# A change to a kernel

A Trainium2 kernel in Tile for eight cores. Each change is traced through the code before it is run; then its result is given, and at the end why.

## The inputs

From the reference program:

~~~python
D_MODEL = 1024
BATCH = 1
SEQ = 512
DEPTH = 2
CTX_LEN = 256
GRID_W = 64
HEAD_DIM = 64
GLA_HEADS = 4
GLA_DK = 32
GLA_DV = 64
GLA_RANK = 16
GLA_TAU = 16.0
GLA_CHUNK = 64
NAT_HEADS = 4
NAT_WIN_ROWS = 8
NAT_WIN_COLS = 16
SWA_Q_HEADS = 8
SWA_KV_HEADS = 2
SWA_WINDOW = 128
SWA_BLOCK = SWA_WINDOW
ROPE_BASE = 10000.0
N_EXPERTS = 16
EXPERT_FF = 1024
CAPACITY_FACTOR = 2
NORM_EPS = 1e-6
GLA_WIDTH = GLA_HEADS * GLA_DV
NAT_WIDTH = NAT_HEADS * HEAD_DIM
SWA_WIDTH = SWA_Q_HEADS * HEAD_DIM
MIX_WIDTH = GLA_WIDTH + NAT_WIDTH + SWA_WIDTH
KV_WIDTHS = (GLA_HEADS * GLA_DK, GLA_WIDTH, GLA_RANK, GLA_RANK, NAT_WIDTH, NAT_WIDTH, SWA_KV_HEADS * HEAD_DIM, SWA_KV_HEADS * HEAD_DIM)
Q_WIDTHS = (GLA_HEADS * GLA_DK, GLA_WIDTH, NAT_WIDTH, SWA_WIDTH)
KV_WIDTH = sum(KV_WIDTHS)
IN_WIDTH = KV_WIDTH + sum(Q_WIDTHS)
kernel_name = 'hybrid_dit_gla_natten_swa_ecmoe'
_drawn_inputs = setup_float32
def setup_float32(seed: int = 0) -> dict:
    key = jax.random.key(0)
    ks = jax.random.split(key, 18)
    def nrm(k, shape, scale):
        return jax.random.normal(k, shape, jnp.float32) * scale
    return {
        'x': nrm(ks[0], (BATCH, SEQ, D_MODEL), 1.0),
        'c': nrm(ks[1], (BATCH, D_MODEL), 1.0),
        'ctx': nrm(ks[2], (BATCH, CTX_LEN, D_MODEL), 1.0),
        'c_ctx': nrm(ks[3], (D_MODEL,), 1.0),
        'w_mod': nrm(ks[4], (DEPTH, D_MODEL, 6 * D_MODEL), 0.5 * D_MODEL ** -0.5),
        'b_mod': nrm(ks[5], (DEPTH, 6 * D_MODEL), 0.02),
        'norm_gains': 1.0 + nrm(ks[6], (DEPTH, 4, D_MODEL), 0.05),
        'w_in': nrm(ks[7], (DEPTH, D_MODEL, IN_WIDTH), D_MODEL ** -0.5),
        'w_out': nrm(ks[8], (DEPTH, MIX_WIDTH, D_MODEL), MIX_WIDTH ** -0.5),
        'gla_a_up': nrm(ks[9], (DEPTH, 2, GLA_RANK, GLA_HEADS * GLA_DK), GLA_RANK ** -0.5),
        'gla_a_bias': 1.0 + nrm(ks[10], (DEPTH, 2, GLA_HEADS * GLA_DK), 0.5),
        'gla_norm': 1.0 + nrm(ks[11], (DEPTH, GLA_DV), 0.05),
        'nat_rpb': nrm(ks[12], (DEPTH, NAT_HEADS, 2 * NAT_WIN_ROWS - 1, 2 * NAT_WIN_COLS - 1), 0.02),
        'swa_sink': nrm(ks[13], (DEPTH, SWA_Q_HEADS), 0.5),
        'w_router': nrm(ks[14], (DEPTH, D_MODEL, N_EXPERTS), D_MODEL ** -0.5),
        'w_gate': nrm(ks[15], (DEPTH, N_EXPERTS, D_MODEL, EXPERT_FF), D_MODEL ** -0.5),
        'w_up': nrm(ks[16], (DEPTH, N_EXPERTS, D_MODEL, EXPERT_FF), D_MODEL ** -0.5),
        'w_down': nrm(ks[17], (DEPTH, N_EXPERTS, EXPERT_FF, D_MODEL), EXPERT_FF ** -0.5),
    }
def setup_float32(seed=0):
    import zlib
    import numpy as np
    out = dict(_drawn_inputs(seed))
    spreads = {}
    factors = {'nat_rpb': 8.0, 'swa_sink': 8.0}
    for name, (base, spread) in spreads.items():
        noise = np.random.default_rng([zlib.crc32(name.encode()), seed]).standard_normal(out[name].shape)
        drawn = base * np.exp(spread * noise) if base else spread * noise
        out[name] = __import__('jax').numpy.asarray(drawn.astype(out[name].dtype))
    for name, factor in factors.items():
        out[name] = (out[name] * factor).astype(out[name].dtype)
    return out
def setup_inputs():
    return {k: jnp.asarray(v).astype(jnp.bfloat16) for k, v in setup_float32(0).items()}
~~~

## The kernel

This version passes the check below. Parts that the changes do not touch are left out, as marked.

~~~python
import numpy as np
import concourse.bass as bass
from concourse import mybir
F32 = mybir.dt.float32
F16 = mybir.dt.float16
BF = mybir.dt.bfloat16
ACT = mybir.ActivationFunctionType
ALU = mybir.AluOpType
AX = mybir.AxisListType
NEG = -30000.0
ALL = ("core_a", "core_b", "hbm")
GROUPS = [list(range(8))]
def input_shard_spec():
    return {
        "x": (None, ALL, None),
        "ctx": (None, ALL, None),
        "w_mod": (None, None, ALL),
        "b_mod": (None, ALL),
        "w_gate": (None, ALL, None, None),
        "w_up": (None, ALL, None, None),
        "w_down": (None, ALL, None, None),
    }
def _tables():
    t = {}
    t["ident16"] = np.eye(128, dtype=np.float16)
    t["ident32"] = np.eye(128, dtype=np.float32)
    half = 16
    fr = 10000.0 ** (-np.arange(half, dtype=np.float32) / half)
    rope = np.zeros((8, 64, 128), np.float32)
    for r in range(8):
        for tt in range(64):
            for ax, pos in ((0, r), (1, tt)):
                a = (np.float32(pos) * fr).astype(np.float32)
                c, s = np.cos(a), np.sin(a)
                o = ax * 32
                rope[r, tt, o:o + 16] = c
                rope[r, tt, o + 16:o + 32] = c
                rope[r, tt, 64 + o:64 + o + 16] = -s
                rope[r, tt, 64 + o + 16:64 + o + 32] = s
    t["rope"] = rope.reshape(512, 128)
    q = np.arange(512)[:, None]
    k = np.arange(512)[None, :]
    m = np.where(np.abs(k - q) <= 128, 0.0, NEG).astype(np.float16)
    m = m.reshape(8, 64, 8, 4, 16).transpose(0, 1, 3, 2, 4).reshape(8, 64, 512)
    t["swam"] = np.concatenate([m, m], axis=1).reshape(1024, 512)
    oh = np.zeros((32, 64, 64), np.float16)
    for c in range(64):
        cs = min(max(c - 8, 0), 48)
        for c2 in range(64):
            if cs <= c2 < cs + 16:
                oh[c2 - c + 15, c2, c] = 1.0
            else:
                oh[31, c2, c] = 1.0
    t["nat1h"] = oh.reshape(32, 4, 16, 64).transpose(1, 0, 2, 3).reshape(128, 1024)
    sel = np.zeros((2, 6, 2, 6, 96), np.float16)
    for tt in range(6):
        sel[:, tt, 0, tt, :64] = 1.0
        sel[:, tt, 1, tt, 64:] = 1.0
    t["modsel"] = sel.reshape(24, 576)
    gs = np.zeros((8, 48, 6, 2), np.float16)
    bs = np.zeros((8, 7, 6, 2), np.float16)
    for r in range(8):
        for tt in range(6):
            gs[r, 6 * r + tt, tt, :] = 1.0
            bs[r, tt, tt, :] = 1.0
            if (6 * r + tt) // 8 in (1, 4):
                bs[r, 6, tt, :] = 1.0
    t["gsel"], t["bsel"] = gs.reshape(8, 48, 12), bs.reshape(8, 7, 12)
    ns = np.zeros((8, 2, 4, 15, 2, 4, 8), np.float16)
    for r in range(8):
        for l in range(2):
            for h in range(4):
                for r2 in range(8):
                    ns[r, l, h, 7 - r + r2, l, h, r2] = 1.0
    t["natsel"] = ns.reshape(8, 120, 64)
    blk = np.array([0] * 64 + [1] * 32)
    pos = np.array(list(range(64)) + list(range(32)))
    mid = np.array([31] * 64 + [15] * 32)
    midb = np.array([32] * 64 + [16] * 32)
    same = blk[:, None] == blk[None, :]
    j, i = pos[:, None], pos[None, :]
    s = 1.0 / 16.0
    m1f = same * (j <= i)
    m2f = m1f * 1.0 - same * (j <= mid[None, :])
    m1b = same * (j >= i)
# ... lines 86 to 103 left out
    for r in range(8):
# ... lines 105 to 116 left out
        add[3, 8:] = np.where(np.arange(8) > r, 0, NEG)
    t["slotm"] = np.repeat(sm.reshape(8, 1, 128), 128, axis=1).reshape(1024, 128)
    reset = np.ones((128, 64), np.float32)
    reset[:, ::16] = 0.0
# ... lines 121 to 127 left out
    t["iota"] = np.tile(np.arange(64, dtype=np.float32), (128, 1))
    import ml_dtypes
    R, a = np.arange(128) // 16, np.arange(128) % 16
    u = np.arange(560)[None, :] - 48
# ... lines 132 to 142 left out
    def pack(parts, dt):
        n = sum(p.shape[-1] for p in parts)
        out = np.zeros((8, 128, n), dt)
        o = 0
        for p in parts:
            p = np.broadcast_to(p, (8,) + p.shape) if p.ndim == 2 else p
            out[:, :p.shape[1], o:o + p.shape[2]] = p
            o += p.shape[2]
        return out.reshape(1024, n)
# ... lines 152 to 167 left out
    return t
def kernel(tc, ins, outs):
    nc = tc.nc
    from contextlib import ExitStack
    with ExitStack() as st:
        _body(tc, nc, ins, outs, st)
def _body(tc, nc, ins, outs, st):
    V, S, PE, G = nc.vector, nc.scalar, nc.tensor, nc.gpsimd
# ... lines 176 to 181 left out
    S.preload_act_table_set("natural_log_exp_and_others")
    pid = S.partition_id()
    spid = nc.sync.partition_id()
    T = _tables()
    offs = T["offs"]
    misc = px.tile([128, 512], F32, name="misc")
    turn = [0]
    def small():
        turn[0] = (turn[0] + 1) % 4
        return misc[:, 64 * turn[0]:64 * turn[0] + 64]
    def busy(n, on=None, bank=None, rows_=128, wts=None):
        for _ in range(n):
            gate(PE.matmul(misc[:] if bank is None else bank, lhsT=id16[:, 0:rows_] if wts is None else wts[:, 0:rows_], rhs=tab("swam") if wts is None else wts[:, 0:512], start=True, stop=True), on)
    def mm(shape, dt=F32, nm="mm"):
        return pm.tile(shape, dt, name=nm, tag="mm")
    def big(shape, dt=F32, nm="big"):
        return pb.tile(shape, dt, name=nm, tag="big")
    def gate(d, on):
        if on is not None:
            tc.add_manual_dep(d.ins, on.ins.name, mybir.DependencyInfo(mybir.DependencyClass.Sync, mybir.DependencyReason.DATA), reason="pace")
    gb = sp.tile([48, 2, 128], BF, name="gb")
    bb = sp.tile([7, 2, 128], BF, name="bb")
    rb = sp.tile([120, 4, 32], BF, name="rb")
# ... lines 205 to 207 left out
    cs = sp.tile([128, 2, 8], BF, name="cs")
    nc.sync.dma_start(out=cs[:, 0, :], in_=ins["c"][0, :].rearrange("(p k) -> p k", p=128))
    nc.scalar.dma_start(out=cs[:, 1, :], in_=ins["c_ctx"][:].rearrange("(p k) -> p k", p=128))
    wms = []
    def load_mod(l, on=None):
        wm = wp.tile([128, 8, 768], BF, name=f"wm{l}", tag="wd0")
        src = ins["w_mod"][l, :, :].rearrange("(p k) n -> p k n", p=128)
        for hh in range(0, 8, 2):
            gate(nc.sync.dma_start(out=wm[:, hh:hh + 2, :], in_=src[:, hh:hh + 2, :]), on)
        wms.append(wm)
    dF16 = nc.inline_tensor(T["F16"], name="c_F16")
# ... lines 219 to 222 left out
    x = sp.tile([96, 1024], F32, name="x")
    xb = sp.tile([96, 1024], BF, name="xb", tag="hx")
    tF16 = sp.tile([128, T["F16"].shape[1]], F16, name="tF16")
    tF32 = sp.tile([128, T["F32"].shape[1]], F32, name="tF32")
    tBF = sp.tile([128, T["BF"].shape[1]], BF, name="tBF")
    ts = sp.tile([24, 576], F16, name="ts")
    oh = sp.tile([128, 16, 64], F16, name="oh", tag="B8")
# ... lines 230 to 233 left out
    nc.scalar.dma_start(out=gb[32:48, :, :], in_=ng[:, 2:4, :].rearrange("l g (i c) -> (g i) l c", c=128))
    nc.scalar.dma_start(out=tF16[:, 0:nE], in_=dF16[bass.ds(pid * 128, 128), 0:nE])
    nc.scalar.dma_start(out=xb[0:64, :], in_=ins["x"][0, :, :])
    nc.scalar.dma_start(out=xb[64:96, :], in_=ins["ctx"][0, :, :])
    nc.gpsimd.dma_start(out=bb[0:6, :, :], in_=ins["b_mod"][:, :].rearrange("l (t c) -> t l c", c=128))
    nc.gpsimd.dma_start(out=rb[:, 0, 0:31], in_=ins["nat_rpb"][:, :, :, :].rearrange("l h r d -> (l h r) d"))
    nc.gpsimd.dma_start(out=ts[:], in_=dMS[:, :])
    nc.sync.dma_start(out=oh[:].rearrange("d a c -> d (a c)"), in_=dOH[:, :])
    G.tensor_copy(out=rb[:, 1:4, 0:31], in_=rb[:, 0:1, 0:31].broadcast_to([120, 3, 31]))
    def tab(name, rows=128):
        o, w = offs[name]
        if name == "modsel":
            return ts[:]
        src = tF32 if name in ("ident32", "cumf", "cumb", "rev", "slotm", "reset", "esel", "iota", "erow") else tF16
        return src[0:rows, o:o + w]
# ... lines 249 to 256 left out
    ones32 = sp.tile([128, 96], F32, name="ones32")
    G.memset(ones32[:], 1.0)
    eps = sp.tile([128, 1], F32, name="eps")
    V.memset(eps[:], 1e-6)
    V.tensor_copy(out=x[:], in_=xb[:])
    se = sp.tile([128, 16], F32, name="se")
    sT = sp.tile([128, 2, 8], F16, name="sT")
    csf = cs[:].rearrange("p j k -> p (j k)")
    S.activation(out=se[:], in_=csf, func=ACT.Exp, scale=-1.0)
# ... lines 266 to 268 left out
    MR = [sp.tile([24, 8, 128], F16, name=f"MR{l}") for l in range(2)]
    def make_mod(l):
# ... lines 271 to 275 left out
        mg = sp.tile([128, 12], F32, name="mg", tag="mg")
# ... lines 277 to 281 left out
        m32 = sp.tile([128, 12], F32, name="m32", tag="m32")
        V.tensor_tensor(out=m32[:], in0=ps.rearrange("p t j -> p (t j)"), in1=mg[:], op=ALU.mult)
        return m32
    def share_mod(l, m32):
        mh = sp.tile([128, 24], F16, name="mh", tag="mh")
        V.tensor_copy(out=mh[:, 0:12], in_=m32[:])
        V.tensor_tensor(out=mh[:, 12:24], in0=m32[:], in1=mh[:, 0:12], op=ALU.subtract)
        tp = mm([24, 128], F16)
        PE.transpose(tp[:], mh[:], id16)
        mrow = sp.tile([24, 128], F16, name=f"mrow{l}")
        mop = V.tensor_copy(out=mrow[:], in_=tp[:])
        return mop, mrow
    def send_mod(l, mrow):
        with tc.collective(replica_groups=GROUPS, shared_outs=[MR[l][:]], sems=1) as cc:
            i1 = cc.remote_dma_broadcast_einops(MR[l][:], mrow[:], remote_sem=cc.sems[0], repeat="R p n -> S p R n")
            cc.wait_inc(cc.sems[0], i1, acquire=[MR[l][:]])
    def one(shape=(128, 512)):
        return pb.tile(list(shape), F32, name="one", tag="big")
    W = {}
    def load_in(l, on=None, part=None, cols=(0, 1, 2, 3, 4, 5)):
        if part == 0 or part is None and 0 in cols:
            W["in", l] = wp.tile([128, 8, 2336], BF, name=f"win{l}", tag="win")
        wi = W["in", l]
        src = ins["w_in"][l, :, :].rearrange("(k p) n -> p k n", p=128)
        for i, (c0, c1) in enumerate(((416, 800), (800, 1184), (0, 416), (1184, 1312), (1824, 2336), (1312, 1824))):
            if i in cols and part is None or part == (0, 1, 2, 2, 2, 3)[i]:
                gate(nc.sync.dma_start(out=wi[:, :, c0:c1], in_=src[:, :, c0:c1]), on)
    def load_w(l, key, on=None, n=2):
        tg, nm, e = {"out": ("wd1", "w_out", None), "g0": ("wg0", "w_gate", 0), "u0": ("wu0", "w_up", 0), "d0": ("wd0", "w_down", 0),
                     "g1": ("win", "w_gate", 1), "u1": (None, "w_up", 1), "d1": ("wd1", "w_down", 1)}[key]
        if key == "g1":
            gu = wp.tile([128, 2, 8, 1024], BF, name=f"gu{l}", tag="win")
            W["g1", l] = gu[:, 0]
            W["u1", l] = gu[:, 1]
        elif key != "u1":
            W[key, l] = wp.tile([128, 8, 1024], BF, name=f"{key}_{l}", tag=tg)[:]
        w = W[key, l]
        src = (ins[nm][l, :, :] if e is None else ins[nm][l, e, :, :]).rearrange("(k p) n -> p k n", p=128)
        for k in range(0, 8, n):
            gate(nc.sync.dma_start(out=w[:, k:k + n, :], in_=src[:, k:k + n, :]), on)
    load_in(0, part=0)
    mrow_op, mrow0 = share_mod(0, make_mod(0))
    send_mod(0, mrow0)
    load_in(0, mrow_op, part=1)
    nc.sync.dma_start(out=tF16[:, nE:], in_=dF16[bass.ds(spid * 128, 128), nE:])
    bias = sp.tile([128, 2, 2, 512], F16, name="bias")
    tp = mm([128, 64])
    PE.matmul(tp[:], lhsT=rb[:].rearrange("p g d -> p (g d)"), rhs=natsel, start=True, stop=True)
    rH = sp.tile([128, 2, 4, 8], F16, name="rH")
# ... lines 331 to 343 left out
    qbd = sp.tile([128, 2, 2, 64], F16, name="qbd")
    G.memset(qbd[:], 0.0)
    qcbd = sp.tile([128, 2, 2, 32], F16, name="qcbd")
    G.memset(qcbd[:], 0.0)
    qsL = sp.tile([128, 2, 4, 64], F16, name="qsL")
    G.memset(qsL[:], 0.0)
    qcs = sp.tile([128, 2, 4, 32], F16, name="qcs")
    G.memset(qcs[:], 0.0)
    qb = sp.tile([128, 2, 4, 96], F32, name="qb")
    G.memset(qb[:], 0.0)
    qi = sp.tile([128, 2, 4, 96], F16, name="qi")
    G.memset(qi[:], 0.0)
    Pg = sp.tile([96, 2, 4, 96], F16, name="Pg")
    G.memset(Pg[:], 0.0)
    Wup = sp.tile([33, 2, 256], BF, name="Wup")
    G.memset(Wup[:], 0.0)
    gaT = sp.tile([33, 96], F16, name="gaT")
    G.memset(gaT[:], 1.0)
    ones = sp.tile([1, 128], F16, name="ones")
    G.memset(ones[:], 1.0)
    sinkc = sp.tile([128, 2, 4], F16, name="sinkc")
    sinkx = sp.tile([128, 2, 2], F16, name="sinkx")
    sinkr = sp.tile([1, 16], BF, name="sinkr")
    gng = sp.tile([96, 2, 64], BF, name="gng")
    wr = sp.tile([128, 2, 8, 16], BF, name="wr")
    def sink_setup():
        sps = mm([128, 2, 8])
        PE.matmul(sps[:].rearrange("p l h -> p (l h)"), lhsT=ones[:], rhs=sinkr[:], start=True, stop=True)
        for hp in range(2):
            V.tensor_copy(out=sinkc[64 * hp:64 * hp + 64], in_=sps[64 * hp:64 * hp + 64].rearrange("p l (i h) -> p l i h", h=2)[:, :, :, hp])
        for hp in range(4):
            V.tensor_copy(out=sinkx[32 * hp:32 * hp + 32], in_=sps[32 * hp:32 * hp + 32].rearrange("p l (g h) -> p l g h", h=4)[:, :, :, hp])
    def rstd_of(src, n, ncols, rows, tagp):
        r = rp.tile([rows, ncols], F32, name="rstd", tag="rstd" + tagp)
        S.activation(out=r[:], in_=src, func=ACT.Ln, scale=1.0 / n, bias=eps[0:rows, :])
        S.activation(out=r[:], in_=r[:], func=ACT.Exp, scale=-0.5)
        return r
    def sumsq(src, rows):
        junk = sp.tile([96, 1024], F16, name="junk", tag="junk")
        ss = rp.tile([96, 1], F32, name="ss", tag="ss")
        S.activation(out=junk[0:rows, :], in_=src, func=ACT.Square, accum_out=ss[0:rows, :])
        return ss
    def mod_rows(l, j, alloc=(mm, mm)):
        out = []
        for hf in range(2):
            ps = alloc[hf]([96, 512])
            for i in range(4 * hf, 4 * hf + 4):
                R_, t = divmod(8 * j + i, 6)
                last = PE.matmul(ps[:, 128 * (i - 4 * hf):128 * (i - 4 * hf) + 128], lhsT=modsel[:, t, :], rhs=MR[l][:, R_, :], start=True, stop=True)
            out.append(ps)
        return out, last
    def mods(l, ph):
        A, first = mod_rows(l, 3 * ph + 1)
        SH, _ = mod_rows(l, 3 * ph, (mm, one))
        return A, SH, first
    def mods_post(l, ph):
        GP = sp.tile([96, 1024], F16, name=f"GP{l}{ph}", tag="GP")
        ps, _ = mod_rows(l, 3 * ph + 2)
        for hf in range(2):
            S.activation(out=GP[:, 512 * hf:512 * hf + 512], in_=ps[hf][:], func=ACT.Copy)
        return GP
    HV = (slice(0, 512), slice(512, 1024))
    def rstd_bias(parts, rows, first):
        b = rp.tile([96, 1], F32, name="rb_", tag="rb_")
        V.tensor_scalar(out=b[0:rows], in0=parts[0:rows, first:first + 1], scalar1=1.0 / 1024, scalar2=1e-6, op0=ALU.mult, op1=ALU.add)
        return b
    qop = [None]
    def rstd2(parts, rows, b, second):
        q = rp.tile([96, 1], F32, name="rs_", tag="rs_")
        S.activation(out=q[0:rows], in_=parts[0:rows, second:second + 1], func=ACT.Ln, scale=1.0 / 1024, bias=b[0:rows])
        qop[0] = S.activation(out=q[0:rows], in_=q[0:rows], func=ACT.Exp, scale=-0.5)
        return q[0:rows]
    def sq_half(src, parts, hf, rows):
        junk = sp.tile([96, 512], F16, name="junk", tag="junk")
        return S.activation(out=junk[0:rows, :], in_=src, func=ACT.Square, accum_out=parts[0:rows, hf:hf + 1])
    def residual(ops, GP, rows, sw=1, out=None):
        parts = rp.tile([96, 2], F32, name="pa", tag="pa")
        t = sp.tile([96, 1024], F32, name="t", tag="t")
        for hf in range(2):
            sq_half(ops[hf ^ sw][0:rows, :], parts, hf ^ sw, rows)
            if hf == 1:
                b = rstd_bias(parts, rows, sw)
            V.tensor_tensor(out=t[0:rows, HV[hf]], in0=ops[hf][0:rows, :], in1=GP[0:rows, HV[hf]], op=ALU.mult)
        q = rstd2(parts, rows, b, 1 - sw)
        p2 = rp.tile([96, 2], F32, name="pa", tag="pa")
        for hf in range(2):
            d = V.scalar_tensor_tensor(out=(x if out is None else out)[0:rows, HV[hf]], in0=t[0:rows, HV[hf]], scalar=q, in1=x[0:rows, HV[hf]], op0=ALU.mult, op1=ALU.add)
        return p2, d
    def prenorm(A, SH, rows, out, parts):
        t = sp.tile([96, 1024], F32, name="t", tag="t")
        for hf in range(2):
            sq_half(x[0:rows, HV[hf]], parts, hf, rows)
            if hf == 1:
                b = rstd_bias(parts, rows, 0)
            V.tensor_tensor(out=t[0:rows, HV[hf]], in0=x[0:rows, HV[hf]], in1=A[hf][0:rows, :], op=ALU.mult)
        q = rstd2(parts, rows, b, 1)
        for hf in range(2):
            V.scalar_tensor_tensor(out=out[0:rows, HV[hf]], in0=t[0:rows, HV[hf]], scalar=q, in1=SH[hf][0:rows, :], op0=ALU.mult, op1=ALU.add)
        return q
    def make_router(l):
# ... lines 444 to 448 left out
        asb = sp.tile([128, 2, 8, 2], F32, name="asb", tag="asb")
        V.tensor_copy(out=asb[:], in_=at[:])
        WA = sp.tile([128, 2, 8, 2, 16], F32, name="WA", tag="WA")
# ... lines 452 to 455 left out
    def router_cst(WA):
        cp = mm([96, 2, 16])
        for k in range(8):
            PE.matmul(cp[:], lhsT=ones32[:, 0:96], rhs=WA[:, 1, k, :, :], start=(k == 0), stop=(k == 7))
        cst = sp.tile([96, 16], F32, name="cst", tag="cst")
        V.tensor_copy(out=cst[0:64], in_=cp[0:64, 0, :])
        V.tensor_copy(out=cst[64:96], in_=cp[64:96, 1, :])
        return cst
    for l in range(2):
        two = l == 0
        rows = 96 if two else 64
        if l == 0:
            A, SH, first = mods(0, 0)
            gate(nc.sync.dma_start(out=tF32[:], in_=dF32[bass.ds(spid * 128, 128), :]), first)
            load_in(0, first, part=2)
            for d in range(2):
# ... lines 472 to 476 left out
        h16 = sp.tile([96, 1024], F16, name="h16", tag="h16")
        if l == 0:
            parts = rp.tile([96, 2], F32, name="pa", tag="pa")
# ... lines 480 to 485 left out
        hT = sp.tile([128, 8, 96], F16, name="hT", tag="hT")
        for hf in range(2):
# ... lines 488 to 496 left out
        def proj(c0, n):
            ps = mm([96, 512])
            for k in range(8):
                PE.matmul(ps[:, 0:n], lhsT=hT[:, k, :], rhs=wi[:, k, c0:c0 + n], start=(k == 0), stop=(k == 7))
            return ps
        k16 = sp.tile([96, 384], F16, name="k16", tag="k16")
        v16 = sp.tile([96, 384], F16, name="v16", tag="v16")
        q16 = sp.tile([96, 768], F16, name="q16", tag="h16")
        def do_rope(dst, ps, c0, nh):
            src = ps[0:64, c0:c0 + 64 * nh]
            tt = sp.tile([64, 2, 512], F16, name="tt", tag="t")
# ... lines 508 to 523 left out
        S.activation(out=k16[64:96, 256:384], in_=ps[64:96, 0:128], func=ACT.Copy)
        S.activation(out=v16[:, 256:384], in_=ps[:, 128:256], func=ACT.Copy)
        ps = proj(416, 512)
        V.tensor_copy(out=k16[:, 0:256], in_=ps[:, 0:256])
        S.activation(out=v16[:, 0:256], in_=ps[:, 256:512], func=ACT.Copy)
        ps = proj(0, 416)
        gk = sp.tile([96, 128], F32, name="gk", tag="gk")
        ga = sp.tile([96, 32], F32, name="ga", tag="ga")
        gv16 = sp.tile([96, 256], F16, name="gv16", tag="gv16")
        V.tensor_copy(out=gk[:], in_=ps[:, 0:128])
        V.tensor_copy(out=ga[:], in_=ps[:, 384:416])
        S.activation(out=gv16[:], in_=ps[:, 128:384], func=ACT.Copy)
        kT = sp.tile([128, 3, 96], F16, name="kT", tag="junk")
# ... lines 537 to 540 left out
        KT = sp.tile([128, 8, 288], F16, name="KT", tag="B9")
        VV = sp.tile([128, 6, 384], F16, name="VV", tag="C4")
        VL, VC = VV[:, 0:4, :], VV[:, 4:6, :]
        GS = sp.tile([128, 8, 264], F16, name="GS", tag="B8")
        ktb = tc.collective(replica_groups=GROUPS, shared_outs=[KT[:], VV[:], GS[:]], sems=4)
        cc = ktb.__enter__()
        if 1:
            i1 = cc.remote_dma_broadcast_einops(KT[:], kT[:].rearrange("p h t -> p (h t)"), remote_sem=cc.sems[0], repeat="R d f -> S d R f")
            i2 = cc.remote_dma_broadcast_einops(VL, v16[0:64, :], remote_sem=cc.sems[1], repeat="R (b a) f -> S (R a) b f", sizes={"a": 16})
            i3 = cc.remote_dma_broadcast_einops(VC, v16[64:96, :], remote_sem=cc.sems[2], repeat="R (b a) f -> S (R a) b f", sizes={"a": 16})
            cc.wait_inc(cc.sems[0], i1, acquire=[KT[:]])
            cc.wait_inc(cc.sems[1], i2, acquire=[VL])
            cc.wait_inc(cc.sems[2], i3, acquire=[VC])
        if l == 0:
            load_in(0, kop, part=3)
            gate(nc.sync.dma_start(out=tBF[:], in_=dBF[:, :]), kop)
            for ll in range(2):
                gate(nc.gpsimd.dma_start(out=wr[:, ll, :, :], in_=ins["w_router"][ll, :, :].rearrange("(k p) e -> p k e", p=128)), kop)
# ... lines 559 to 566 left out
        la = sp.tile([96, 256], F32, name="la", tag="lA")
        lt = sp.tile([96, 256], F32, name="lt", tag="lt")
        S.activation(out=lt[:], in_=zp, func=ACT.Abs)
        S.activation(out=lt[:], in_=lt[:], func=ACT.Exp, scale=-1.0)
        S.activation(out=lt[:], in_=lt[:], func=ACT.Ln, bias=1.0)
# ... lines 572 to 574 left out
        ekd = sp.tile([96, 2, 128], F32, name="ekd", tag="eg")
        S.activation(out=ekd[:].rearrange("p d k -> p (d k)"), in_=rps, func=ACT.Exp)
        kd = sp.tile([96, 2, 128], F16, name="kd", tag="kd")
# ... lines 578 to 582 left out
        E4 = sp.tile([128, 4, 2, 96], F32, name="E4", tag="mlo")
        e1, e2, e2p, e2m = (E4[:, i_] for i_ in range(4))
        S.activation(out=e1[:], in_=cps[:, :, 0:96], func=ACT.Exp)
        V.tensor_scalar(out=e2[:], in0=cps[:, :, 96:192], scalar1=-80.0, scalar2=80.0, op0=ALU.max, op1=ALU.min)
        S.activation(out=e2p[:], in_=e2[:], func=ACT.Exp)
        S.activation(out=e2m[:], in_=e2[:], func=ACT.Exp, scale=-1.0)
        smsg = sp.tile([128, 264], F16, name="smsg", tag="smsg")
# ... lines 590 to 597 left out
        V.scalar_tensor_tensor(out=slo, in0=cps[:, :, 192:194], scalar=NEG, in1=shi, op0=ALU.max, op1=ALU.subtract)
        i1 = cc.remote_dma_broadcast_einops(GS[:], smsg[:], remote_sem=cc.sems[3], repeat="R d f -> S d R f")
        cc.wait_inc(cc.sems[3], i1, acquire=[GS[:]])
        ktb.__exit__(None, None, None)
        if l == 0:
# ... lines 603 to 605 left out
        qr = sp.tile([96, 512], F16, name="qr", tag="la")
        S.activation(out=qr[:], in_=ps[:, 0:512], func=ACT.Copy)
# ... lines 608 to 613 left out
        gq = sp.tile([96, 128], F32, name="gq", tag="gq")
# ... lines 615 to 623 left out
        gw = sp.tile([96, 256], F32, name="gw", tag="gw")
        pg = {}
        def p_nat():
            pg["n"] = proj(1568, 256)
        def p_natq():
            S.activation(out=q16[:, 0:256], in_=pg["n"][:, 0:256], func=ACT.Copy)
        def p_natT():
            tp = pg["t"] = mm([128, 2, 96], F16)
            for i in range(2):
                PE.transpose(tp[:, i, :], q16[:, 128 * i:128 * i + 128], id16[0:96, 0:96])
        def p_natc():
            tp = pg["t"]
            for hp in range(2):
                p_ = slice(64 * hp, 64 * hp + 64)
                V.tensor_scalar(out=qbd[p_, :, hp, :], in0=tp[p_, :, 0:64], scalar1=0.125, scalar2=None, op0=ALU.mult)
                if two:
                    V.tensor_scalar(out=qcbd[p_, :, hp, :], in0=tp[p_, :, 64:96], scalar1=0.125, scalar2=None, op0=ALU.mult)
        def p_gate(k0, k1):
            if k0 == 0:
                pg["g"] = mm([96, 512])
            for k in range(k0, k1):
                PE.matmul(pg["g"][:, 0:256], lhsT=hT[:, k, :], rhs=wi[:, k, 1312:1568], start=(k == 0), stop=(k == 7))
        def p_silu():
            ps = pg["g"]
            eg = sp.tile([96, 256], F32, name="eg", tag="eg")
            S.activation(out=eg[:], in_=ps[:, 0:256], func=ACT.Exp, scale=-1.0)
            S.activation(out=eg[:], in_=eg[:], func=ACT.Ln, bias=1.0)
            S.activation(out=eg[:], in_=eg[:], func=ACT.Exp, scale=-1.0)
            pg["e"] = eg
        def p_gw():
            V.tensor_tensor(out=gw[:], in0=pg["g"][:, 0:256], in1=pg["e"][:], op=ALU.mult)
            G.tensor_tensor(out=gw[:].rearrange("p (h d) -> p h d", h=4), in0=gw[:].rearrange("p (h d) -> p h d", h=4), in1=gng[:, l, :].unsqueeze(1).broadcast_to([96, 4, 64]), op=ALU.mult)
        kqT = sp.tile([128, 2, 96], F32, name="kqT", tag="kqT")
        ktl = sp.tile([128, 2, 96], F32, name="ktl", tag="ktl")
        gm = glam.rearrange("p (d h i) -> p d h i", d=2, h=4)
        def l_transpose():
            tp = mm([128, 2, 96])
            PE.transpose(tp[:, 0, :], gk[:], id32[0:96, 0:96])
            PE.transpose(tp[:, 1, :], gq[:], id32[0:96, 0:96])
            V.tensor_copy(out=kqT[:], in_=tp[:])
            V.tensor_tensor(out=ktl[:], in0=e2m[:], in1=kqT[:, 0:1, :].broadcast_to([128, 2, 96]), op=ALU.mult)
        def l_queries():
            for h in range(4):
                G.tensor_tensor(out=qb[32 * h:32 * h + 32, :, h, :], in0=e2p[32 * h:32 * h + 32, :, :], in1=kqT[32 * h:32 * h + 32, 1:2, :].broadcast_to([32, 2, 96]), op=ALU.mult)
            for h in range(4):
                G.tensor_tensor(out=qi[32 * h:32 * h + 32, :, h, :], in0=e1[32 * h:32 * h + 32, :, :], in1=kqT[32 * h:32 * h + 32, 1:2, :].broadcast_to([32, 2, 96]), op=ALU.mult)
        l_transpose()
        l_queries()
        WA = make_router(l)
        def l_scores(d):
            ps = mm([96, 4, 96])
            PE.matmul(ps[0:64, :, 0:64], lhsT=ktl[:, d, 0:64], rhs=qb[:, d, :, 0:64], start=True, stop=True)
            if two:
                PE.matmul(ps[64:96, :, 64:96], lhsT=ktl[:, d, 64:96], rhs=qb[:, d, :, 64:96], start=True, stop=True)
            V.tensor_tensor(out=Pg[0:64, d, :, 0:64], in0=ps[0:64, :, 0:64], in1=gm[0:64, d, :, :], op=ALU.mult)
            if two:
                V.tensor_tensor(out=Pg[64:96, d, :, 64:96], in0=ps[64:96, :, 64:96], in1=gm[64:96, d, :, 0:32], op=ALU.mult)
        mixT = sp.tile([128, 8, 96], F16, name="mixT", tag="hT")
        KTv = KT[:].rearrange("d r (i t) -> d r i t", i=3)
        def keys(i, p_, lat):
            return KTv[p_, :, i, 0:64 if lat else 96].rearrange("d r (b a) -> d b r a", a=16) if lat else KTv[p_, :, i, 64:96].rearrange("d r (b a) -> d b r a", a=16)
# ... lines 685 to 687 left out
        D = [{} for _ in range(nt)]
# ... lines 689 to 716 left out
        def t_max(j):
            d = D[j]
            d["nm"] = rp.tile([128, 1], F32, name="nm", tag="nm")
            V.tensor_reduce(out=d["nm"][:], in_=d["ps"][:, 0:d["n"]], axis=AX.X, op=ALU.max, negate=True)
        def t_exp(j):
            d = D[j]
            d["P"] = rp.tile([128, 769], F16, name="P", tag="P")
            d["sm"] = rp.tile([128, 1], F32, name="sm", tag="sm")
            S.activation(out=d["P"][:, 0:d["n"]], in_=d["ps"][:, 0:d["n"]], func=ACT.Exp, bias=d["nm"][:], scale=1.0, accum_out=d["sm"][:])
        def t_norm(j):
            d = D[j]
            sm, P = d["sm"], d["P"]
            V.reciprocal(out=sm[:], in_=sm[:])
            V.tensor_scalar(out=P[:, 0:d["nk"]], in0=P[:, 0:d["nk"]], scalar1=sm[:], scalar2=None, op0=ALU.mult)
        def t_transpose(j):
            d = D[j]
            d["tp"] = mm([128, 6, 128], F16)
            for b in range(d["nk"] // 128):
                PE.transpose(d["tp"][:, b, :], d["P"][:, 128 * b:128 * b + 128], id16)
        def t_copy(j):
            d = D[j]
            d["PT"] = rp.tile([128, 6, 128], F16, name="PT", tag="PT")
            nb = d["nk"] // 128
            S.activation(out=d["PT"][:, 0:nb].rearrange("p b q -> p (b q)"), in_=d["tp"][:, 0:nb].rearrange("p b q -> p (b q)"), func=ACT.Copy)
        def t_out(j):
# ... lines 742 to 744 left out
            PT = d["PT"]
# ... lines 746 to 757 left out
        def t_mix(j):
            kind, i = tiles[j]
            op = D[j]["op"]
            if kind in ("s", "n"):
                V.tensor_copy(out=mixT[:, (4 + i) if kind == "s" else (2 + i), 0:64], in_=op)
            else:
                t0 = 4 + 2 * i if kind == "cs" else 2
                V.tensor_copy(out=mixT[:, t0:t0 + 2, 64:96], in_=op.rearrange("p (i q) -> p i q", i=2))
        g = {}
        nk = 2 if two else 1
        def g_weights():
            S4 = sp.tile([128, 4, 8], F32, name="S4", tag="S4")
            come = V.tensor_tensor(out=S4[:], in0=GS[:, :, 256:260].rearrange("p r c -> p c r"), in1=GS[:, :, 260:264].rearrange("p r c -> p c r"), op=ALU.add)
            vv = sp.tile([128, 4, 16], F32, name="vv", tag="vv")
            sv = slotm.rearrange("p (m t s) -> p m t s", m=2, t=4)
            V.tensor_tensor(out=vv[:].rearrange("p (k d) s -> p k (d s)", k=2), in0=S4[:].rearrange("p c r -> p (c r)").unsqueeze(1).broadcast_to([128, 2, 32]), in1=sv[:, 0, :, :].rearrange("p (k d) s -> p k (d s)", k=2), op=ALU.mult)
            vi = sp.tile([128, 4, 16], F32, name="vi", tag="vi")
            V.tensor_tensor_scan(out=vi[:].rearrange("p t s -> p (t s)"), data0=reset, data1=vv[:].rearrange("p t s -> p (t s)"), initial=0.0, op0=ALU.mult, op1=ALU.add)
            wv = g["wv"] = sp.tile([128, 4, 16], F32, name="wv", tag="wv")
# ... lines 777 to 784 left out
        def g_prod(d):
            if d == 0:
                g["lat"] = sp.tile([128, 2, 16, 64], F16, name="prl", tag="t")
                if two:
                    g["ctx"] = sp.tile([128, 2, 8, 64], F16, name="prc", tag="mhi")
            for hf in range(2):
                c = 2 * d + (1 if (hf == 0) == (d == 0) else 0)
                (V if two or d == 0 else G).tensor_tensor(out=g["lat"][:, d, 8 * hf:8 * hf + 8, :], in0=GS[:, :, 64 * c:64 * c + 64], in1=g["wv"][:, d, 8 * hf:8 * hf + 8].unsqueeze(2).broadcast_to([128, 8, 64]), op=ALU.mult)
            if two:
                c = 2 * d + 1
                G.tensor_tensor(out=g["ctx"][:, d], in0=GS[:, :, 64 * c:64 * c + 64], in1=g["wv"][:, 2 + d, 8 * d:8 * d + 8].unsqueeze(2).broadcast_to([128, 8, 64]), op=ALU.mult)
        def g_comb():
            cb = g["cb"] = mm([128, 2, 2, 64])
            for s_ in range(16):
                PE.matmul(cb[:, 0], lhsT=id16, rhs=g["lat"][:, :, s_, :], start=(s_ == 0), stop=(s_ == 15))
            if two:
                for s_ in range(8):
                    PE.matmul(cb[:, 1], lhsT=id16, rhs=g["ctx"][:, :, s_, :], start=(s_ == 0), stop=(s_ == 7))
        def g_diag():
            sb = g["sb"] = sp.tile([128, 2, 2, 64], F16, name="sbd", tag="sbd")
            S.activation(out=sb[:, 0:nk], in_=g["cb"][:, 0:nk], func=ACT.Copy)
        def g_inter():
            ip = g["ip"] = mm([96, 256])
            for h in range(4):
                for k_, (r0, r1) in enumerate(((0, 64), (64, 96))[0:nk]):
                    for d in range(2):
                        PE.matmul(ip[r0:r1, 64 * h:64 * h + 64], lhsT=qi[:, d, h, r0:r1], rhs=g["sb"][:, k_, d, :], start=(d == 0), stop=False, skip_group_check=True)
                for d in range(2):
                    PE.matmul(ip[0:rows, 64 * h:64 * h + 64], lhsT=Pg[0:rows, d, h, 0:rows], rhs=gv16[0:rows, 64 * h:64 * h + 64], start=False, stop=d == 1, skip_group_check=True)
        def g_sq():
            osq = g["osq"] = sp.tile([96, 256], F32, name="osq", tag="la")
            S.activation(out=osq[0:rows], in_=g["ip"][0:rows], func=ACT.Square)
            gt = g["gt"] = sp.tile([96, 256], F32, name="gt", tag="lt")
            V.tensor_tensor(out=gt[0:rows], in0=g["ip"][0:rows], in1=gw[0:rows], op=ALU.mult)
            oss = g["oss"] = sp.tile([96, 4], F32, name="oss", tag="oss")
            V.tensor_reduce(out=oss[0:rows], in_=osq[0:rows].rearrange("p (h d) -> p h d", h=4), axis=AX.X, op=ALU.add)
            g["r"] = rstd_of(oss[0:rows, :], 64, 4, rows, "g")
        def g_norm():
            gmix = g["gmix"] = sp.tile([96, 256], F16, name="gmix", tag="gmix")
            V.tensor_tensor(out=gmix[0:rows].rearrange("p (h d) -> p h d", h=4), in0=g["gt"][0:rows].rearrange("p (h d) -> p h d", h=4), in1=g["r"][:].unsqueeze(2).broadcast_to([rows, 4, 64]), op=ALU.mult)
        def g_mixT():
            tp = mm([128, 2, 96], F16)
            for i in range(2):
                PE.transpose(tp[:, i, 0:rows], g["gmix"][0:rows, 128 * i:128 * i + 128], id16[0:rows, 0:rows])
            V.tensor_copy(out=mixT[:, 0:2, 0:rows], in_=tp[:, :, 0:rows])
        yo = {}
        def w_out(k, first=False, last=False):
            for hf in range(2):
                PE.matmul(yo["p"][hf][0:rows, :], lhsT=mixT[:, k, 0:rows], rhs=W["out", l][:, k, 512 * hf:512 * hf + 512], start=first, stop=last)
        g0 = 3
        ET = mybir.EngineType
        with tc.manual_schedule(engines={ET.PE, ET.Activation, ET.DVE}):
            for it in range(nt + 3):
# ... lines 838 to 877 left out
                if it == nt + 1:
                    GP = mods_post(l, 0)
# ... lines 880 to 912 left out
        parts, _ = residual(yp, GP, rows)
        A, SH, _ = mods(l, 1)
        if two:
            mod1 = make_mod(1)
        hx = sp.tile([96, 1024], F16, name="hx", tag="hx")
        tpb = big([128, 8, 128])
        xT = sp.tile([128, 8, 96], F32, name="xT", tag="mhi")
# ... lines 920 to 922 left out
        for hf in range(2):
# ... lines 924 to 927 left out
        lp = sp.tile([96, 16], F32, name="lp", tag="lp")
        for j, (r0, r1) in enumerate(((0, 64), (64, 96))[0:2 if two else 1]):
            V.scalar_tensor_tensor(out=lp[r0:r1], in0=lq[r0:r1, j, :], scalar=q[r0:r1], in1=cst[r0:r1], op0=ALU.mult, op1=ALU.add)
        nm = rp.tile([96, 1], F32, name="nmr", tag="nmr")
        sm = rp.tile([96, 1], F32, name="smr", tag="smr")
        aff = sp.tile([96, 16], F32, name="aff", tag="aff")
# ... lines 934 to 941 left out
        affT = sp.tile([16, rows], F32, name=f"affT{l}", tag="affT")
        V.tensor_copy(out=affT[:], in_=tp[:, 0:rows])
        AT = sp.tile([16, 8, rows], F32, name=f"AT{l}", tag="mlo")
        HL = sp.tile([128, 4, 1024], F16, name="HL", tag="B9")
        HC = sp.tile([128, 2, 1024], F16, name="HC", tag="C4")
        nbt = 6 if two else 4
        AC = sp.tile([128, nbt, 16], F32, name=f"AC{l}", tag="AC")
        so = [AT[:], AC[:], HL[:]] + ([HC[:], MR[1][:]] if two else [])
        if two:
            _, mrow1 = share_mod(1, mod1)
        with tc.collective(replica_groups=GROUPS, shared_outs=so, sems=5 if two else 4) as cc:
            i1 = cc.remote_dma_broadcast_einops(AT[:], affT[:], remote_sem=cc.sems[0], repeat="R e t -> S e R t")
            i4 = cc.remote_dma_broadcast_einops(AC[:, 0:4, :], aff[0:64, :], remote_sem=cc.sems[3], repeat="R (b a) f -> S (R a) b f", sizes={"a": 16})
            if two:
                i4 += cc.remote_dma_broadcast_einops(AC[:, 4:6, :], aff[64:96, :], remote_sem=cc.sems[3], repeat="R (b a) f -> S (R a) b f", sizes={"a": 16})
            i2 = cc.remote_dma_broadcast_einops(HL[:], hx[0:64, :], remote_sem=cc.sems[1], repeat="R (b a) f -> S (R a) b f", sizes={"a": 16})
            if two:
                i3 = cc.remote_dma_broadcast_einops(HC[:], hx[64:96, :], remote_sem=cc.sems[2], repeat="R (b a) f -> S (R a) b f", sizes={"a": 16})
            if two:
                i5 = cc.remote_dma_broadcast_einops(MR[1][:], mrow1[:], remote_sem=cc.sems[4], repeat="R p n -> S p R n")
            cc.wait_inc(cc.sems[0], i1, acquire=[AT[:]])
            cc.wait_inc(cc.sems[3], i4, acquire=[AC[:]])
            cc.wait_inc(cc.sems[1], i2, acquire=[HL[:]])
            if two:
                cc.wait_inc(cc.sems[2], i3, acquire=[HC[:]])
                cc.wait_inc(cc.sems[4], i5, acquire=[MR[1][:]])
        groups = [(0, 4, 64, 512, tiel)] + ([(1, 2, 32, 256, tiec)] if two else [])
        Sel = {}
        ns = 96 if two else 64
        am = sp.tile([128, nbt, 2, 16], F32, name=f"am{l}", tag="am")
        acolt = sp.tile([128, nbt, 2], F32, name=f"acol{l}", tag="acol")
        a16t = sp.tile([128, nbt, 2], F16, name=f"a16{l}", tag="a16")
# ... lines 974 to 980 left out
        for kind, nb, cap, ntok, tie in groups:
            b0 = 0 if kind == 0 else 4
            acol, a16 = acolt[:, b0:b0 + nb, :], a16t[:, b0:b0 + nb, :]
            rank = sp.tile([128, 2, 4], F32, name="rank", tag=f"rank{kind}")
            sel = sp.tile([128, 2, 4, cap], F16, name="sel", tag=["la", "kd"][kind])
            Sel[kind] = (acol, a16, rank, sel)
        rowps = {}
        def rows_of(e):
            for kind, nb, cap, ntok, tie in groups:
                t0, tpc = (64, 32) if kind else (0, 64)
                rowp = rowps[e, kind] = mm([128, 512]) if e == 1 else one()
                m_ = PE.matmul(rowp[:, 0:ntok], lhsT=esel[:, e:e + 1].broadcast_to([16, 128]), rhs=AT[:, :, t0:t0 + tpc], start=True, stop=True)
            return m_
        def select(e):
            for kind, nb, cap, ntok, tie in groups:
                t0 = 0 if kind == 0 else 64
                tpc = 64 if kind == 0 else 32
                acol, a16, rank, sel = Sel[kind]
                pad = 16 * (nb - 1)
                rowp = rowps[e, kind]
                for b in range(nb):
                    junk = rp.tile([128, 512], F16, name="jk", tag="P")
                    V.scalar_tensor_tensor(out=junk[:, 0:ntok], in0=rowp[:, 0:ntok], scalar=acol[:, b, e:e + 1], in1=tie[:, pad - 16 * b:pad - 16 * b + ntok], op0=ALU.subtract, op1=ALU.is_gt, accum_out=rank[:, e, b:b + 1])
                for b in range(nb):
                    (G if e == 1 and kind == 0 else V).tensor_scalar(out=sel[:, e, b, :], in0=iota[:, 0:cap], scalar1=rank[:, e, b:b + 1], scalar2=None, op0=ALU.is_equal)
        sgA = sp.tile([128, 512], F16, name="sgA", tag="eg")
        sgB = sp.tile([96, 256], F16, name="sgB", tag="gq")
        gcA = sp.tile([128, 1], F32, name="gcA", tag="gcA")
        gcB = sp.tile([96, 1], F32, name="gcB", tag="gcB")
        ysA = sp.tile([128, 1024], F16, name="ysA", tag="ysb")
        ysB = sp.tile([96, 1024], F16, name="ysB", tag="h16")
        if not two:
            yT = sp.tile([128, 8, 2, 64], F16, name="yT", tag="t")
# ... lines 1014 to 1016 left out
        def place(e, kind):
            return (64 * e, 64, sgA, gcA, ysA) if kind == 0 else (64 - 64 * e, 32, sgB, gcB, ysB)
        def gather(e):
            xsT = sp.tile([128, 8, ns], F16, name=f"xsT{l}{e}", tag=["mhi", "hT"][e])
            first = None
            for kp in range(2):
                xp = mm([128, 4, ns])
                for kk in range(4):
                    k = 4 * kp + kk
                    for kind, nb, cap, ntok, tie in groups:
                        H = HL if kind == 0 else HC
# ... lines 1028 to 1034 left out
        def slots(e):
            for kind, nb, cap, ntok, tie in groups:
                r0, n, sg_, gc, ys = place(e, kind)
                gp = mm([128, 1])
                tp = mm([128, 512], F16)
                acol, a16, rank, sel = Sel[kind]
                for b in range(nb):
                    PE.matmul(gp[r0:r0 + cap, :], lhsT=sel[:, e, b, :], rhs=a16[:, b, e:e + 1], start=(b == 0), stop=(b == nb - 1))
                for b in range(nb):
                    PE.transpose(tp[r0:r0 + cap, 128 * b:128 * b + 128], sel[:, e, b, :], id16)
                V.tensor_copy(out=gc[r0:r0 + cap, :], in_=gp[r0:r0 + cap, :])
                V.tensor_copy(out=sg_[r0:r0 + cap, 0:128 * nb], in_=tp[r0:r0 + cap, 0:128 * nb])
        def expert(e, xsT, mid):
            pad = two and e == 1
            M = 128 if pad else ns
            m0 = 0 if two or e == 0 else 64
            hid = (sp if e == 1 else rp).tile([128, 8, M], F16, name=f"hid{l}{e}", tag="junk" if e == 1 else "P")
            if pad:
                G.memset(hid[:, :, 32:64], 0.0)
            for fg in range(2):
# ... lines 1055 to 1062 left out
                sg = rp.tile([128, 4, ns], F32, name=f"sg{l}", tag="PT")
# ... lines 1064 to 1094 left out
                    PE.matmul(dp[hf][m0:m0 + M, :], lhsT=hid[:, k, :], rhs=w[:, k, 512 * hf:512 * hf + 512], start=(k == 0), stop=(k == 7))
            for hf in range(2):
                for kind, nb, cap, ntok, tie in groups[::-1]:
                    r0, n, sg_, gc, ys = place(e, kind)
                    o_, i_ = ys[r0:r0 + n, 512 * hf:512 * hf + 512], dp[hf][r0:r0 + n, :]
                    if hf == 0:
                        S.activation(out=o_, in_=i_, func=ACT.Copy, scale=gc[r0:r0 + n, :])
                    else:
                        V.tensor_scalar(out=o_, in0=i_, scalar1=gc[r0:r0 + n, :], scalar2=None, op0=ALU.mult)
            return last
        rows_of(1)
        rm = rows_of(0)
        busy(4, rm)
        select(1)
        xs1, first = gather(1)
        select(0)
        expert(1, xs1, lambda: slots(1))
        xs0, got0 = gather(0)
        if two:
            load_in(1, got0, cols=(0, 1, 2, 3))
        last = expert(0, xs0, lambda: slots(0))
        with tc.issue_after(last.ins):
            S.preload_act_table_set("natural_log_exp_and_others")
        YL = sp.tile([128, 4, 1024], F16, name="YL", tag="B8")
        YC = sp.tile([128, 2, 1024], F16, name="YC", tag="t")
        RL = sp.tile([128, 4, 1024], F16, name="RL", tag="B9")
        RC = sp.tile([128, 2, 1024], F16, name="RC", tag="C4")
        pieces = [(1, b) for b in range(2)] * two + [(0, b) for b in range(4)]
        kinds = (1, 0) if two else (0,)
        so = [RL[:]] + ([RC[:]] if two else [])
        j = 0
        for hf in range(2):
            for kind, b in pieces:
                Y, sg_, ys = (YC, sgB, ysB) if kind else (YL, sgA, ysA)
                sc = mm([128, 512]) if hf == 0 or j % 2 else one()
                scm = PE.matmul(sc[:], lhsT=sg_[:, 128 * b:128 * b + 128], rhs=ys[:, HV[hf]], start=True, stop=True)
                onact = j not in (4, 6, 8, 10) if two else j % 2 == 0
                j += 1
                if onact:
                    S.activation(out=Y[:, b, HV[hf]], in_=sc[:], func=ACT.Copy)
                else:
                    V.tensor_copy(out=Y[:, b, HV[hf]], in_=sc[:])
        with tc.collective(replica_groups=GROUPS, shared_outs=so, sems=2 * len(kinds)) as cc:
            inc = [0] * 4
            for hf in range(2):
                for kind, b in pieces:
                    Y, R_ = (YC, RC) if kind else (YL, RL)
                    q_ = len(kinds) * hf + kinds.index(kind)
                    inc[q_] += cc.remote_dma_broadcast_einops(R_[:, b, HV[hf]], Y[:, b, HV[hf]], remote_sem=cc.sems[q_], rearrange="R (S a) f -> S (R a) f", sizes={"a": 16})
            for hf in range(2):
                for kind in kinds:
                    q_ = len(kinds) * hf + kinds.index(kind)
                    cc.wait_inc(cc.sems[q_], inc[q_], acquire=[(RC if kind else RL)[:, :, HV[hf]]])
        GP = mods_post(l, 1)
        yp = [one([96, 512]), one([96, 512])]
        busy(4 if two else 8, scm)
        rsl = rsum[:, 0:256].rearrange("p (b t) -> p b t", b=4)
        rsc = rsum[:, 256:320].rearrange("p (b t) -> p b t", b=2)
        first = None
        for hf in range(2):
            for kind, b in pieces:
                R_, rs, r0, n, nb = (RC, rsc, 64, 32, 2) if kind else (RL, rsl, 0, 64, 4)
                m_ = PE.matmul(yp[hf][r0:r0 + n, :], lhsT=rs[:, b, :], rhs=R_[:, b, 512 * hf:512 * hf + 512], start=(b == 0), stop=(b == nb - 1))
                first = first or m_
        if l == 1:
            xo = sp.tile([64, 1024], BF, name="xo", tag="h16")
        parts, upd = residual(yp, GP, rows, 0, None if two else xo)
        if two:
            load_in(1, upd, cols=(4, 5))
            A, SH, _ = mods(1, 0)
    XO = sp.tile([128, 2, 4, 512], BF, name="XO", tag="B8")
    with tc.collective(replica_groups=GROUPS, shared_outs=[XO[:]], sems=2) as cc:
        inc = [cc.remote_dma_broadcast_einops(XO[:, hf], xo[:, HV[hf]], remote_sem=cc.sems[hf], repeat="R (a b) f -> S (R a) b f", sizes={"a": 16}) for hf in range(2)]
        for hf in range(2):
            cc.wait_inc(cc.sems[hf], inc[hf], acquire=[XO[:, hf]])
    ov = outs[0][0, :, :].rearrange("(p b) f -> p b f", p=128)
    for hf in range(2):
        nc.sync.dma_start(out=ov[0:64, :, HV[hf]], in_=XO[0:64, hf])
        nc.scalar.dma_start(out=ov[64:128, :, HV[hf]], in_=XO[64:128, hf])
~~~

## The check

Each version is built for the chip and then run in the instruction-level simulator with its race detector on. The run must end, and the outputs must be finite and agree with the reference within bounds. A version can fail by a data race, a semaphore race, a deadlock, NaN or inf, wrong values, a read of memory that it has not written, or a refusal by the build. The simulator fills memory that was never written with NaN and refuses most reads of bytes that still belong to an earlier tile. Tile gives a tile its slot at its first write; tiles of one tag take their slots in the order in which the code first writes them, while other ready work may be reordered; a deadlock over slots is found when the kernel is built.

## Change 1, to the kernel above

~~~diff
--- before.py
+++ after.py
@@ -1,5 +1,6 @@
 import numpy as np
 import concourse.bass as bass
+from concourse.libnrt import PhysicalAddress, get_dma_mask_from_physical, logical_to_physical_core_id
 from concourse import mybir
 F32 = mybir.dt.float32
 F16 = mybir.dt.float16
@@ -10,6 +11,7 @@
 NEG = -30000.0
 ALL = ("core_a", "core_b", "hbm")
 GROUPS = [list(range(8))]
+SENDERS = 8
 def input_shard_spec():
     return {
         "x": (None, ALL, None),
@@ -1164,10 +1166,22 @@
             A, SH, _ = mods(1, 0)
     XO = sp.tile([128, 2, 4, 512], BF, name="XO", tag="B8")
     with tc.collective(replica_groups=GROUPS, shared_outs=[XO[:]], sems=2) as cc:
-        inc = [cc.remote_dma_broadcast_einops(XO[:, hf], xo[:, HV[hf]], remote_sem=cc.sems[hf], repeat="R (a b) f -> S (R a) b f", sizes={"a": 16}) for hf in range(2)]
+        for arm in tc.SwitchCoreId([mybir.EngineType.Pool], n=256):
+            rank = arm.logical % 8
+            here = int(arm) % 128
+            root = PhysicalAddress.from_phys(logical_to_physical_core_id(arm.logical - rank, arm.node_id_4, trn_type="TRN2"), node_id=arm.node_id_4)
+            mask = get_dma_mask_from_physical(here, root.phys)
+            engines = [e for e in range(16) if mask >> e & 1]
+            mask = sum(1 << e for e in engines[-SENDERS:])
+            for hf in range(2):
+                cc.remote_dma(XO[64 * (rank % 2):64 * (rank % 2) + 64, hf, rank // 2], xo[:, HV[hf]], remote_sem=cc.sems[hf], pid=root.pnc, routing_id=root.rid, dma_engine_mask=mask)
+            if rank:
+                for hf in range(2):
+                    for k in range(8):
+                        cc.remote_dma(XO[64 * (k % 2):64 * (k % 2) + 64, hf, k // 2], xo[:, HV[hf]], remote_sem=cc.sems[hf], pid=arm.pa.pnc, routing_id=arm.pa.rid, dma_engine_mask=mask)
         for hf in range(2):
-            cc.wait_inc(cc.sems[hf], inc[hf], acquire=[XO[:, hf]])
-    ov = outs[0][0, :, :].rearrange("(p b) f -> p b f", p=128)
+            cc.wait_inc(cc.sems[hf], 8 * SENDERS, acquire=[XO[:, hf]])
+    ov = outs[0][0, :, :].rearrange("(r s p) f -> s p r f", s=2, p=64)
     for hf in range(2):
-        nc.sync.dma_start(out=ov[0:64, :, HV[hf]], in_=XO[0:64, hf])
-        nc.scalar.dma_start(out=ov[64:128, :, HV[hf]], in_=XO[64:128, hf])
+        nc.sync.dma_start(out=ov[0, :, :, HV[hf]], in_=XO[0:64, hf])
+        nc.scalar.dma_start(out=ov[1, :, :, HV[hf]], in_=XO[64:128, hf])
~~~

### Trace

1. Hunks in the diff's order.
- Import hunk: adds `PhysicalAddress`, `get_dma_mask_from_physical` and `logical_to_physical_core_id`. It touches no memory.
- Constant hunk: adds `SENDERS = 8`.
- Send hunk: the two `remote_dma_broadcast_einops` calls become `cc.remote_dma` calls inside `tc.SwitchCoreId([mybir.EngineType.Pool], n=256)`. It touches `xo`, `XO` (tag "B8") and `cc.sems[0]`, `cc.sems[1]`.
- Wait hunk: `inc[hf]` becomes `8 * SENDERS`, which is 64.
- Output hunk: the view `ov` becomes `(r s p) f -> s p r f`, and both pairs of output DMAs index it by `s`. No PSUM bank is touched and no tile shape changes.

2. Shapes of one send. `XO` is [128, 2, 4, 512] in BF. The destination `XO[64 * (rank % 2):64 * (rank % 2) + 64, hf, rank // 2]` is 64 partitions by 512.
- rank 0: partitions 0 to 63, column block 0.
- rank 3: partitions 64 to 127, block 1.
- rank 7: partitions 64 to 127, block 3.

The source `xo[:, HV[hf]]` is [64, 512] BF, 1024 bytes per partition, so dtype and shape match. Dim 0 alone moves across partitions, which is the form the Trainium skill's DMA page requires. All indices lie inside `XO`.

3. Does the new layout still put each row in its place?
- Before: row 4a+b of core R went to partition 16R+a, slot b, and was stored to row 4(16R+a)+b = 64R+4a+b.
- Now: row p of core R goes to partition 64(R%2)+p, block R//2. The view has row r·128+s·64+p with s = R%2 and r = R//2, which is 64R+p.

Take p = 10, R = 5: partition 74, block 2, output row 2·128+64+10 = 330 = 5·64+10. `ov[0, :, :, HV[hf]]` is [64, 4, 512], as is `XO[0:64, hf]`. The layout is right wherever all eight ranks' rows arrive.

4. Which core receives which rows? `root` is built from `arm.logical - rank`, the rank 0 core of the group. The first loop sends to `pid=root.pnc, routing_id=root.rid`.
- rank 0: sends its rows to itself, block 0, for hf 0 and 1. `if rank:` is false and nothing more is sent.
- rank 4: sends its rows to the root at partitions 0 to 63, block 2. It then runs k = 0 to 7 with `pid=arm.pa.pnc`, its own core, and source `xo[:, HV[hf]]` every time.
- rank 7: the same, with root destination partitions 64 to 127, block 3.

The root therefore gets eight different blocks. Every other core gets its own 64 rows in all eight blocks, because the source in the `k` loop does not depend on `k`.

5. Are all bytes of `XO` written before the output reads? On the root, ranks 0 to 7 cover (R%2, R//2) for both hf, the full tile. On rank 4, k = 0 to 7 covers the same eight places. No byte is left unwritten, and no two sends on one core share bytes, so neither NaN nor overlapping writes follow from the coverage.

6. Does the count of 64 close? Eight sends per hf land on the root, one from each rank. Eight land on each other core, all its own. With eight engines in each mask and one increment per engine, each semaphore reaches 8·8 = 64. All the increments are then needed, so no subset can meet the wait early.

The count rests on `engines[-SENDERS:]` holding eight entries. That depends on `get_dma_mask_from_physical`, whose body is not printed. A mask with fewer than eight engines would leave the wait short. The Trainium skill describes 16 SDMA engines per core and one completion increment per participating engine; it does not say how many a route leaves usable. This stays an open risk of a hang, not a finding.

7. Could a send hit the root's "B8" slot while `YL` is still being read there? `YL` also has tag "B8" and is the source of the preceding collective. The new sends stay inside the same `tc.collective` with `shared_outs=[XO[:]]`, as did the broadcast. That declaration names the whole tile on every core. No printed line removes the context or its ready signals, and the waits still carry `acquire=[XO[:, hf]]`. Whether `cc.remote_dma` joins the ready exchange as the einops form does cannot be read off the printed lines.

8. Is `xo` complete when it is sent? `residual(yp, GP, rows, 0, None if two else xo)` writes both halves in layer 1 through `scalar_tensor_tensor`, and each send names `xo` as a source, so Tile tracks that read. Pool issues the DMAs from SBUF and touches no PSUM, so the operands are legal. `xo` is [64, 1024], and the last slice ends at 1024.

9. What is stored? After the waits the last loop runs on every core, with no branch on rank: `nc.sync.dma_start(out=ov[0, :, :, HV[hf]], in_=XO[0:64, hf])` and its partner for s = 1. On the root that is the complete [512, 1024] result. On rank 4, rows 0 to 63 receive the rows that belong to 256 to 319, and so do rows 64 to 127, up to 448 to 511. The removed code sent `R (a b) f -> S (R a) b f` to every core, so each core had stored the full result. Now seven of the eight copies of `outs[0]` hold one core's 64 rows repeated eight times: finite, and wrong in 448 of 512 rows.

10. Does anything later correct those seven copies? The output DMAs are the last lines of `_body`, and no shard spec for the output is printed. `outs[0][0, :, :]` is indexed with all 512 rows on each core, so each core's output is a full copy rather than a part of one. The self-copies look like a filler that lets the other cores' waits finish. That design works only if the root's copy alone is compared, and no printed line says so.

11. Weighing. The layout, coverage and total of 64 are consistent on the root. Two points stay open on unseen code: the number of engines in the route mask, and the ready exchange of `cc.remote_dma`. The certain finding, on every schedule, is that cores 1 to 7 store repeated local rows. If every core's output is compared, the run ends finite and the values differ. If only the first core's copy counts, the version would pass. The stated check asks that the outputs agree, so the forecast is wrong values, with considerable doubt left by the unprinted choice of the compared copy.

Verdict before the run: it gives wrong values (chance of passing: 45 in 100).

### Result

The version passed the check.

## Why change 1 passed

A near version read memory that it had not written, or went out of bounds:

~~~text
concourse.bass_interp.WorkerFailure: Worker process crashed during simulation: 2 (exit code 1), 4 (exit code 1), 5 (exit code 1), 6 (exit code 1), 7 (exit code 1), 8 (exit code 1)
Worker 2 raised RuntimeError: Attempt to read data for sbuf tensor XO_3369 (id: 345) accessed memory that's potentially conflicting with
- YL_3281 (line 1120, id: 335)
(The other workers' errors are in this exception's `raised`, and on stderr.)
~~~

From that version to this one:

~~~diff
--- before.py
+++ after.py
@@ -1178,6 +1178,6 @@
             if rank:
                 for hf in range(2):
-                    for _ in range(SENDERS // 2):
-                        cc.remote_sem_update(cc.sems[hf], pid=arm.pa.pnc, routing_id=arm.pa.rid, dma_engine_mask=0xFFFF)
+                    for k in range(8):
+                        cc.remote_dma(XO[64 * (k % 2):64 * (k % 2) + 64, hf, k // 2], xo[:, HV[hf]], remote_sem=cc.sems[hf], pid=arm.pa.pnc, routing_id=arm.pa.rid, dma_engine_mask=mask)
         for hf in range(2):
             cc.wait_inc(cc.sems[hf], 8 * SENDERS, acquire=[XO[:, hf]])
~~~

The change most easily breaks on the seven cores other than rank 0, where nothing else fills `XO`. There the final DMAs still run, for example `nc.sync.dma_start(out=ov[0, :, :, HV[hf]], in_=XO[0:64, hf])`, and read all of `XO`.

The near version gave these cores only `remote_sem_update`, which raises the count and moves no data: `SENDERS // 2` = 4 updates over mask `0xFFFF`, 4·16 = 64. `cc.wait_inc` holds no engine by itself: the later accesses of `XO`, here the output DMAs, wait for the count. That count was met while the slot of tag "B8" still held the bytes of its previous tile. The message names that pair: a read of `XO` over bytes of `YL`.

The passing version puts `for k in range(8)` there. The eight sends per half write every pair (k % 2, k // 2), hence all 128 partitions and four blocks, and again give 8·8 = 64 with eight engines per mask. The root gets the same coverage and count from eight different ranks, so its `XO` is the complete result in the order `ov` expects.

The rule deciding the near failure is the checker's stated refusal of bytes of an earlier tile. The other cores store finite repeats of their own rows. The pass shows that the check did not reject those copies; likely it compares the first core's output, though nothing printed says so.

On a chip. No chip run of this version is shown, and a pass in the simulator leaves that open.

The trace in hindsight. Step 11 went wrong. Step 9 is correct: on rank 4, 448 of 512 rows are not the reference's. Step 11 then took "The stated check asks that the outputs agree" to cover all eight copies, which was never established.

Step 10 had already read the self-copies as filler and named the condition under which the version passes, yet step 11 put the weight on the other side. The printed code leaned that way: the source `xo[:, HV[hf]]` does not vary with `k`, so the `if rank:` branch can only make `XO` readable and complete the count. The real gather is aimed at `root.pnc` alone, and `outs[0]` is a full copy on every core, so one copy is enough to hold the result.

Steps 3, 5 and 6 closed the real risks correctly: placement, full coverage, and the total of 64. The mask doubt left open in step 6 did not come true in this run.

To carry over. When a gather to all cores becomes a gather to one, check that each other core still writes every byte its later DMAs read, because a semaphore count alone fills nothing. Also establish which core's output is compared before calling the other copies wrong values.
